# A change to a kernel

A Trainium2 kernel in raw Bass. Each change is traced through the code before it is run; then its result is given, and at the end why.

## The inputs

From the reference program:

~~~python
D_MODEL = 2048
BATCH = 1
SEQ = 256
DEPTH = 1
DEC_BATCH = 8
DEC_SEQ = 4
PAST_LEN = 2048
PAGE_SIZE = 128
N_META = 16
ATTN_WIDTH = D_MODEL // 2
N_HEADS = 8
HEAD_DIM = ATTN_WIDTH // N_HEADS
N_KV_HEADS = 4
ROT_DIM = HEAD_DIM // 4
N_IDX_HEADS = 8
IDX_DIM = 64
IDX_ROT_DIM = IDX_DIM // 4
TOPK_MAX = 256
POOL_WIDTH = D_MODEL - ATTN_WIDTH
POOL_WINDOWS = (2, 4, 8, 16)
POOL_GROUP = POOL_WIDTH // len(POOL_WINDOWS)
POOL_CTX = max(POOL_WINDOWS) - 1
MIX_WIDTH = ATTN_WIDTH + POOL_WIDTH
D_FF = 5632
CONV_WIDTH = 3
ROPE_THETA = 500000.0
Q_BLOCK = 128
LN_EPS = 1e-5
DEEPNORM_ALPHA = (2.0 * DEPTH) ** 0.25
DEEPNORM_BETA = (8.0 * DEPTH) ** -0.25
IN_SIZES = (N_HEADS * HEAD_DIM, N_KV_HEADS * HEAD_DIM, N_KV_HEADS * HEAD_DIM,
            N_IDX_HEADS * IDX_DIM, IDX_DIM, N_IDX_HEADS, POOL_WIDTH)
IN_WIDTH = sum(IN_SIZES)
IN_OFFSETS = tuple(int(o) for o in np.cumsum(IN_SIZES)[:-1])
kernel_name = "hymba_dsa_pool_convffn_deepnorm_step"
~~~

The reference program's inputs, by name, type and shape:

~~~text
x_prompt: float32 [1, 256, 2048]
x_sample: float32 [8, 4, 2048]
cache_k: float32 [1, 160, 128, 4, 128]
cache_v: float32 [1, 160, 128, 4, 128]
cache_idx_k: float32 [1, 160, 128, 64]
state_pool: float32 [1, 8, 15, 1024]
state_conv: float32 [1, 8, 2, 11264]
page_table: int32 [8, 16]
meta_tokens: float32 [16, 2048]
w_in: float32 [1, 2048, 3656]
w_pool: float32 [1, 4, 256, 256]
pool_scale: float32 [1, 1024]
w_out: float32 [1, 2048, 2048]
ln1_g: float32 [1, 2048]
ln1_b: float32 [1, 2048]
w_up: float32 [1, 2048, 11264]
conv_w: float32 [1, 3, 11264]
conv_b: float32 [1, 11264]
w_down: float32 [1, 5632, 2048]
ln2_g: float32 [1, 2048]
ln2_b: float32 [1, 2048]
~~~

## The kernel

This version passes the check below. Parts that the changes do not touch are left out, as marked.

~~~python
import numpy as np
import concourse.bass as bass
from concourse import mybir
from contextlib import ExitStack
D = 2048
META, SEQ, DB, DQ = 16, 256, 8, 4
TP = META + SEQ
TS = DB * DQ
T = TP + TS
NH, KVH, HD = 8, 4, 128
IH, ID = 8, 64
PAST, PAGE = 2048, 128
# ... lines 13 to 22 left out
ALPHA = 2.0 ** 0.25
SCALE = HD ** -0.5
NEG = float(np.finfo(np.float32).min)
FAR = 1.0e30
KB = D // 128
FB = DFF // 128
CK, CW = 2, 512
RING = 3
IKW = ID + IH
IQ0, IK0, Q0 = 0, 8, 10
KS, PS, VS = 26, 34, 50
MO, AO = 58, 74
NOUT = 4
UP0, NUP = 90, DFF // 256
DN0, NDN = UP0 + 8 * NUP, 4
DNC = FB // CK
END = DN0 + DNC * NDN
SL_IQ, SL_Q, SL_K, SL_P, SL_V, SL_M, SL_A, SL_UP = 0, 1, 3, 4, 6, 7, 11, 15
SL_DN = SL_UP + NUP
M0 = META - 2
NQ = T - M0
NY = T - META
PT = TP - M0
NW = NQ + 2
KR, VR, VP = 16, 16, 6
NSTEP, UNIT = 8, 4
SEG = 544
NSEG = 4 * SEG
P_EXT = CTX + TP + DB * (CTX + DQ)
PS0 = CTX + TP
P_OUT = PS0 - CTX
U_EXT = PT + DB * (2 + DQ) + 4
UO = PT + DB * (2 + DQ) - 2
PQ = ((14, 104, 66, 0), (64, 104, 168, 66), (168, 104, 272, 234))
KC = (0, 102, 200, 272)
NEW = T - KC[2]
TURNED = ((0, 66, 0, 50, 0), (66, 102, 0, 104, 50), (168, 66, 38, 66, 154),
          (234, 102, 0, 104, 220), (336, 98, 0, 104, 324), (434, 72, 32, 72, 428))
TURN = ((58, (0, 1)), (59, (2, 3)), (60, (4, 5)), (61, (6, 7)), (62, ()))
FILL = {0: (63, (8,)), 1: (None, (9,)), 2: (64, (10,)), 3: (None, (11,)), 4: (None, (12,)), 5: (None, (13,)),
# ... lines 63 to 69 stand in the diff
YS = 3
X1_AT = {5: (0,), 6: (1,), 7: (2, 3), 8: (4,), 9: (5,), 14: (6,), 15: (7,), 16: (8, 9), 17: (10,),
         22: (11,), 23: (12,), 24: (13, 14), 25: (15,)}
HFIRST = 34
def h_block(k):
    return (k + HFIRST) % FB
def slot_of(n):
    return n % RING
def loads(n):
    return n // RING + 1
def key_page(j):
    step, b, i = j // 16, j // UNIT % 4, j % UNIT
    return NPG * (4 * (step // 4) + b) + 4 * (step % 4) + i
def units_after(i):
    twice = (9, 12, 15, 18, 21, 25)
    if i < 3 or i == 7 or i > 29:
        return range(0)
    first = i - 3 - (i > 7) + sum(d < i for d in twice)
    return range(first, first + 1 + (i in twice))
def layer(nc, xT, w_iq, w_ik, w_in, w_out, w_up, w_down, kT_cache, v_cache, ik_cache, pages,
          pool_ctx, conv_ctx, w_pool, pool_scale, ln1, ln2, conv_p,
          ident_c, e8_c, sel_c, new_c, rope_c, count_c,
          yT, kT_out, vT_out, ikT_out, pT_out, cT_out):
    f32, f32r, i32 = mybir.dt.float32, mybir.dt.float32r, mybir.dt.int32
    ALU, ACT, AX = mybir.AluOpType, mybir.ActivationFunctionType, mybir.AxisListType
    at = [-(-nc.sbuf_base // 32) * 32]
    def region(size):
        start = at[0]
        at[0] += -(-size // 32) * 32
        return start
    def put(name, shape, dt=f32, where=None):
        if where is None:
            where = region(4 * int(np.prod(shape[1:])))
        return nc.alloc_sbuf_tensor_at(name, shape, dt, offset=where)
    xr = region(2 * KB * T * 4)
    x_hi = put("x_hi", [128, KB, T], f32r, xr)
    x_lo = put("x_lo", [128, KB, T], f32r, xr + KB * T * 4)
    p_tok = put("p_tok", [128, 2, 4, NPG, 32], f32, xr)
    p_new = put("p_new", [128, 2, 128], f32, xr + 2 * NPG * 512)
    v_ring_x = put("v_ring_x", [128, VR - VP, 512], f32, xr + 2 * NPG * 512 + 1024)
    ln_b = put("ln_b", [128, 9, NY], f32, xr)
    sq = put("sq", [128, KB, NQ], f32, xr + KB * T * 4)
# ... lines 112 to 115 left out
    ones = put("ones", [128, 128])
    ln1_sb = put("ln1_sb", [128, 2, KB])
    ln2_sb = put("ln2_sb", [128, 2, KB])
    psc = put("psc", [128, 8])
    tiny = put("tiny", [128, 16])
# ... lines 121 to 127 left out
    ln_s = put("ln_s", [128, 12])
# ... lines 129 to 138 left out
    x_raw = put("x_raw", [128, KB, T], f32, r1)
# ... lines 140 to 145 left out
    y_hi = put("y_hi", [128, KB, NW], f32r, r1)
    r2 = region(KB * T * 4)
# ... lines 148 to 150 left out
    k_ring = put("k_ring", [128, KR, 512], f32, r2 + 4 * KB * T - 2048 * KR)
    z1 = put("z1", [128, KB, T], f32, r2)
# ... lines 153 to 165 left out
    y_lo = put("y_lo", [128, KB, NW], f32r, r4)
# ... lines 167 to 171 left out
    ln_a = put("ln_a", [128, 5, NQ], f32, r4 + KB * NW * 4)
    assert r4 + KB * NW * 4 + 5 * NQ * 4 <= r5 + 2 * (PAST + TS) * 4
# ... lines 174 to 203 left out
    at[0] = second
    h_hi = put("h_hi", [128, FB, NY], f32r)
    h_lo = put("h_lo", [128, FB, NY], f32r)
# ... lines 207 to 214 left out
    z2 = put("z2", [128, KB, NY], f32, f2)
    assert f2 + KB * NY * 4 <= nc.sbuf_usable_end
    with ExitStack() as ctx:
        G = ctx.enter_context(nc.psum_tensor("G", [128, 4, 512], f32))
        A = ctx.enter_context(nc.psum_tensor("A", [128, 4, 512], f32))
        def sem(name):
            return ctx.enter_context(nc.semaphore(name))
# ... lines 222 to 257 left out
        squared, part_mm, part_a, part_b, total_mm = sem("squared"), sem("part_mm"), sem("part_a"), sem("part_b"), sem("total_mm")
# ... lines 259 to 261 left out
        mean_kept, var_done, sd_done, rstd_kept, rstd_mm = (
            sem("mean_kept"), sem("var_done"), sem("sd_done"), sem("rstd_kept"), sem("rstd_mm"))
# ... lines 264 to 343 left out
        def _(sp):
# ... lines 345 to 448 left out
            for k, n in [(k, 2) for k in range(0, KB - 2, 2)] + [(KB - 2, 1), (KB - 1, 1)]:
# ... lines 450 to 453 left out
                sp.dma_start(yT[:, k:k + n, META:T], z2[:, k:k + n, :]).then_inc(rows_out, 16)
            sp.wait_ge(rows_out, 16 * (4 + KB // 2))
        @block.tensor
        def _(pe):
# ... lines 458 to 461 left out
            def chunk(n, s, k0, first, last, rhs, width, between=None):
                c = slot_of(n)
                pe.wait_ge(lo_done, n + 1)
                for j in range(4):
                    if k0 == first and s:
                        pe.wait_ge(g_free, 4 * (s - 1) + j + 1)
                    for k in range(k0, k0 + CK):
                        o = CW * (k - k0) + 128 * j
                        xh, xl = rhs(k)
                        mm = three(G[:, j, 0:width], w_hi[:, c, o:o + 128], w_lo[:, c, o:o + 128], xh, xl,
# ... lines 472 to 474 left out
                    elif k0 + CK - 1 == last:
# ... lines 476 to 478 left out
            def chunk_by_block(n, s, k0, first, rhs, width, ready):
                c = slot_of(n)
                for k in range(k0, k0 + CK):
                    ready(k)
                    for j in range(4):
# ... lines 484 to 487 left out
                        mm = three(G[:, j, 0:width], w_hi[:, c, o:o + 128], w_lo[:, c, o:o + 128], xh, xl,
# ... lines 489 to 499 left out
            def keep_busy(count):
                for _ in range(count):
                    pe.matmul(A[:, 3, 0:128], ones[:], ones[:], start=True, stop=True)
# ... lines 503 to 509 left out
            for c in range(2, 8):
                pe.wait_ge(x_low, c + 1)
                chunk(c, SL_IQ, CK * c, 0, KB - 1, x_late, NQ)
# ... lines 513 to 519 left out
            for c in range(8):
                chunk(Q0 + c, SL_Q, CK * c, 0, KB - 1, x_late, NQ)
                if c == 5:
                    pe.wait_ge(consts_in, 96)
                    pe.wait_ge(ik_kept, 2)
                    for a in range(2):
                        t0 = PQ[1 + a][0]
                        pe.transpose(A[0:104, 1, IH * a:IH * a + IH], iw_t[:, t0:t0 + 104], ident[0:IH, 0:IH])
# ... lines 528 to 557 left out
            for c in range(8):
                chunk(Q0 + 8 + c, SL_Q + 1, CK * c, 0, KB - 1, x_late, NQ)
# ... lines 560 to 576 left out
            def prompt_index(h):
# ... lines 578 to 583 left out
                for t0, n, keys, col in PQ[1:]:
                    mm = pe.matmul(A[0:n, 1 + h % 2, col - PQ[1][3]:col - PQ[1][3] + keys], iq_t[o:o + 64, h // 2, t0:t0 + n],
# ... lines 586 to 634 left out
            for i in range(32):
# ... lines 636 to 646 left out
                chunk(n, s, CK * c, 0, KB - 1, x_all, T, mid)
# ... lines 648 to 687 left out
            def prompt_scores(n):
                if n % 2 == 0 and n:
                    pe.wait_ge(pa_lo, n)
                for t0, rows, keys, col in PQ:
                    mm = pe.matmul(A[0:rows, 0, col:col + keys], q_t[:, n, t0:t0 + rows], k_t[:, n // 2, 0:keys],
# ... lines 693 to 720 left out
            def value_turn(a):
                if a:
                    pe.wait_ge(v_kept, a)
                t0, t1 = (*KC[0:3], T)[a:a + 2]
                for h in range(KVH):
                    mm = pe.transpose(A[0:t1 - t0, 3, 128 * h:128 * h + 128], v_t[:, h, t0:t1], ident[:])
# ... lines 727 to 779 left out
            def m_chunk(n):
                c = (n - MO) % 4
                chunk(n, SL_M + (n - MO) // 4, 8 + CK * c, 8, KB - 1, mix_parts, NQ)
# ... lines 783 to 828 left out
            pe.wait_ge(sa_lo, 1)
            def shift_sum(z, last_slab, round_):
                pe.wait_ge(g_free, 4 * last_slab + 1)
                pe.matmul(A[:, 0, 0:z.shape[2]], ones[:], z[:, 0, :], start=True, stop=True).then_inc(shift_mm, 1)
            def first_sums():
                pe.wait_ge(g_free, 4 * SL_UP)
                for acc, src, ready, squares_done, bank in ((1, z1q, z_gathered, 0, 1), (2, sq, sq_gathered, KB, 2)):
                    pe.wait_ge(ready, 1)
                    if squares_done:
                        pe.wait_ge(squared, squares_done)
                    first = FIRST_GATHERED[acc - 1]
                    for k in range(first, 16):
                        q = 32 * (k % 4)
                        mm = pe.matmul(A[q:q + 32, bank, 0:NQ], ones[:, 0:32], ln_a[:, acc] if k == first else src[:, k, :],
                                       start=k < first + 4, stop=k >= 12)
                    mm.then_inc(part_mm, 1)
            def first_spread():
                for bank, part, kept in ((3, 3, part_a), (0, 4, part_b)):
                    pe.wait_ge(kept, 1)
                    pe.matmul(A[:, bank, 0:NQ], ones[:], ln_a[:, part, :], start=True, stop=True).then_inc(total_mm, 1)
            def sums(z, tmp, slab, round_):
                n = z.shape[2]
                pe.wait_ge(z_gathered, 1 + GATHERED)
                pe.wait_ge(sq_gathered, 1 + GATHERED)
                pe.matmul(A[0:32, 1, 0:n], ones[:, 0:32], tmp[:, 1, :], start=True, stop=False)
                pe.matmul(A[32:64, 2, 0:n], ones[:, 0:32], tmp[:, 2, :], start=True, stop=False)
                for q in range(4):
                    pe.wait_ge(g_free, 4 * (slab + 3) + q + 1)
                    mm = pe.matmul(A[32 * q:32 * q + 32, 1, 0:n], ones[:, 0:32], z[:, 12 + q, :], start=q != 0, stop=True)
                mm.then_inc(part_mm, 1)
                for q in range(4):
                    pe.wait_ge(squared, KB * round_ + 12 + q + 1)
                    mm = pe.matmul(A[32 * q:32 * q + 32, 2, 0:n], ones[:, 0:32], tmp[:, 5 + q, :], start=q != 1, stop=True)
                mm.then_inc(part_mm, 1)
            def warm(count):
                for _ in range(count):
                    pe.matmul(G[:, 0, 0:128], ones[:], ones[:], start=True, stop=True)
            def totals(tmp, n, round_):
                pe.wait_ge(part_a, round_ + 1)
                pe.matmul(A[:, 3, 0:n], ones[:], tmp[:, 3, :], start=True, stop=True).then_inc(total_mm, 1)
                for a in range(2):
                    pe.wait_ge((part_a, part_b)[a], round_ + 1)
                    for i, t0 in enumerate((0, 128, n - 128)):
                        mm = pe.matmul(A[:, 0, 4 * a + i:4 * a + i + 1], tmp[:, 3 + a, t0:t0 + 128], ones[:, 0:1],
                                       start=True, stop=True)
                mm.then_inc(total_mm, 1)
                warm(2)
                pe.wait_ge(rstd_kept, 2)
                for i, t0 in enumerate((0, 128, 256)):
                    m = min(128, n - t0)
                    mm = pe.matmul(A[:, 1, t0:t0 + m], ln_s[:, 6 + i:7 + i].to_broadcast([128, 128]), ident[:, 128 - m:128],
                                   start=True, stop=True)
                mm.then_inc(rstd_mm, 1)
            z1q = z1[:, :, M0:T]
            for s in range(NOUT):
                for c in range(4):
                    chunk(AO + 4 * s + c, SL_A + s, CK * c, 0, 7, mix_parts, NQ)
                    if s == 1 and c == 0:
                        shift_sum(z1q, SL_A, 0)
            def y_parts(k):
                return y_hi[:, k], y_lo[:, k]
            for i in range(YS):
                for c in range(8):
                    if i == 0:
                        pe.wait_ge(y_low, CK * c + CK + 1)
                    chunk(UP0 + 8 * i + c, SL_UP + i, CK * c, 0, KB - 1, y_parts, NW)
                    if i == 0 and c == 0:
                        first_sums()
                    if i == 0 and c == 1:
                        first_spread()
            for i in range(YS, NUP):
                for c in range(8):
                    if i == YS:
                        pe.wait_ge(x1_lo, CK * c + CK)
                    chunk(UP0 + 8 * i + c, SL_UP + i, CK * c, 0, KB - 1, x_late, NQ)
            for s in range(NDN):
                for c in range(DNC):
                    if s == 0 and c == 0:
                        pe.wait_ge(h_split, 2 * NUP - 2)
                    if s == 0 and c == (2 * NUP - 2) // CK:
                        pe.wait_ge(h_split, 2 * NUP)
                    chunk(DN0 + DNC * s + c, SL_DN + s, CK * c, 0, FB - 1, h_parts, NY)
                    if s == 1 and c == 2:
                        shift_sum(z2, SL_DN, 1)
            sums(z2, ln_b, SL_DN, 1)
            totals(ln_b, NY, 1)
        @block.gpsimd
        def _(pool):
            PL = mybir.EngineType.Pool
            pool.memset(ones[:], 1.0).then_inc(preset, 1)
            pool.memset(tiny[:], EPS).then_inc(preset, 1)
# ... lines 920 to 936 left out
            for i, (t0, n, keys, col) in enumerate(PQ):
                view = p_score[0:n, col:col + keys]
                pool.affine_select(out=view, in_=view, pattern=[[-1, keys]], compare_op=ALU.is_ge,
                                   fill=NEG if i else -FAR, base=t0, channel_multiplier=1).then_inc(p_causal, 1)
# ... lines 941 to 948 left out
            def centre(z, tmp, blocks, round_):
                pool.wait_ge(mean_kept, round_ + 1)
                for k in blocks:
                    pool.tensor_tensor(z[:, k], z[:, k], tmp[:, 0], ALU.subtract).then_inc(centred, 1)
            def gather(z, tmp):
                for k in range(1, 12):
# ... lines 955 to 960 left out
                    pool.tensor_tensor(tmp[:, 1], z[:, 0] if k == 1 else tmp[:, 1], z[:, k], ALU.add).then_inc(z_gathered, 1)
                    pool.wait_ge(squared, KB + k + 1)
                    if k > 1:
                        pool.wait_ge(sq_gathered, k)
                    pool.tensor_tensor(tmp[:, 2], tmp[:, 5] if k == 1 else tmp[:, 2], tmp[:, 5 + k % 4],
                                       ALU.add).then_inc(sq_gathered, 1)
# ... lines 967 to 976 left out
            pool.wait_ge(y_low, KB + 1)
            centre(z1[:, :, M0:T], ln_a, CENTRE[0], 0)
# ... lines 979 to 994 left out
            for k in range(KB):
                pool.tensor_tensor(z2[:, k], x_hi[:, k, META:T].bitcast(f32), x_lo[:, k, META:T].bitcast(f32),
                                   ALU.add).then_inc(residual, 1)
            gather(z2, ln_b)
            centre(z2, ln_b, CENTRE[1], 1)
        @block.scalar
        def _(act):
# ... lines 1002 to 1044 left out
            for j in range(4):
                wait_tile(act, SL_IQ, j, IK0 - 1)
                act.activation(iq_t[:, j, M0:T], G[:, j, 0:NQ], ACT.Copy).then_inc(g_free, 1)
# ... lines 1048 to 1063 left out
            act.activation(wtok[0:104].rearrange("p a h -> p (a h)"), A[0:104, 1, 0:16], ACT.Copy,
                           scale=w_scale).then_inc(wtok_kept, 1)
# ... lines 1066 to 1072 left out
            def keep_q(s, last):
                for j in range(4):
                    wait_tile(act, s, j, last)
                    act.activation(q_t[:, 4 * (s - SL_Q) + j, M0:T], G[:, j, 0:NQ], ACT.Copy).then_inc(g_free, 1)
# ... lines 1077 to 1099 left out
            def keep_p(s, m0, last):
                for j in range(4):
# ... lines 1102 to 1104 left out
                    act.activation(p_ext[:, m0 + j, CTX:CTX + TP], G[:, j, 0:TP], ACT.Copy).then_inc(act_own, 1)
                    act.activation(samples(p_ext[:, m0 + j, PS0:P_EXT], CTX + DQ, CTX, DQ),
                                   G[:, j, TP:T].rearrange("p (b q) -> p b q", q=DQ), ACT.Copy).then_inc(g_free, 1)
# ... lines 1108 to 1111 left out
            def keep_exp(g):
                act.wait_ge(s_top, g + 1)
                act.activation(s_all[:, g, :], s_all[:, g, :], ACT.Exp, bias=stat[:, 12 + g:13 + g], scale=SCALE,
                               accum_out=stat[:, 14 + g:15 + g]).then_inc(s_exp, 1)
            def keep_map(g):
                if g == 0:
                    act.wait_ge(k_used, 30)
                for m in (2 * g, 2 * g + 1):
                    act.wait_ge(pool_mm, m + 1)
                    act.activation(m_hi[:, m, M0:T], A[:, 2 + m % 2, 0:NQ], ACT.Copy, scale=psc[:, m:m + 1]).then_inc(m_high, 1)
            for i in range(32):
# ... lines 1123 to 1138 left out
                if i == 7:
                    for j in range(4):
                        wait_tile(act, SL_K, j, last)
                        act.activation(k_t[:, j], G[:, j, 0:T], ACT.Copy).then_inc(g_free, 1)
                if i in (15, 23):
                    keep_p(SL_P + (i - 15) // 8, (i - 15) // 2, last)
                if i == 31:
                    for j in range(4):
                        wait_tile(act, SL_V, j, last)
                        act.activation(v_t[:, j], G[:, j, 0:T], ACT.Copy).then_inc(g_free, 1)
# ... lines 1149 to 1184 left out
            def keep_mix(g):
                act.wait_ge(o_read, 5 * (g + 1))
                act.wait_ge(s_rsum, 1)
                act.activation(o_mix[:, g, :], A[:, 3, 128 * g:128 * g + 128], ACT.Copy,
                               scale=stat[:, 16 + g:17 + g]).then_inc(mix_kept, 1)
            for i, (f, units) in enumerate(TURN):
# ... lines 1191 to 1197 left out
                if i == 3:
                    act.wait_ge(pn_t, 1)
                    act.wait_ge(preset, 9)
                    act.activation(p_new[0:NEW].rearrange("p g t -> p (g t)"), A[0:NEW, 0, 0:256], ACT.Copy,
                                   scale=is_new[0:NEW, 0:1]).then_inc(pn_kept, 1)
# ... lines 1203 to 1216 left out
            for n in range(NH):
                act.wait_ge(pa_m, n + 1)
                for i, (t0, rows, keys, col) in enumerate(PQ):
                    act.activation(prob[0:rows, col:col + keys], prob[0:rows, col:col + keys], ACT.Exp,
                                   bias=tiny[0:rows, 3 + i:4 + i], scale=SCALE,
                                   accum_out=tiny[0:rows, 6 + i:7 + i]).then_inc(pa_e, 1)
# ... lines 1223 to 1228 left out
                fill(6 * p + 2 * h + 1)
                if h:
                    act.wait_ge(pa_o, p + 1)
                    act.activation(a_hi[:, 2 * p:2 * p + 2, M0:M0 + 154], A[:, 0, 0:308].rearrange("p (h c) -> p h c", h=2),
                                   ACT.Copy).then_inc(pa_hi, 1)
                    act.activation(a_hi[:, 2 * p:2 * p + 2, M0 + 154:TP], A[:, 1, 0:208].rearrange("p (h c) -> p h c", h=2),
                                   ACT.Copy).then_inc(pa_hi, 1)
                    fill(6 * p + 4)
                    fill(6 * p + 5)
            keep_mix(1)
            hi(74)
            act.wait_ge(sa_t, 1)
            act.activation(a_hi[:, :, TP:T].rearrange("p m (g c) -> p g m c", g=2),
                           A[:, 2, 0:256].rearrange("p (g m c) -> p g m c", g=2, m=NH), ACT.Copy).then_inc(sa_hi, 1)
            hi(75)
            def keep_shift(tmp, round_):
                act.wait_ge(shift_mm, round_ + 1)
                if round_:
                    act.wait_ge(residual, KB)
                act.activation(tmp[:, 0], A[:, 0, 0:tmp.shape[2]], ACT.Copy, scale=1.0 / 128).then_inc(shift_kept, 1)
            def first_squares(g):
                for k in range(4 * g, 4 * g + 4):
                    if g == 0:
                        act.wait_ge(shifted, k + 1)
                    else:
                        act.wait_ge(g_free, 4 * SL_A + k + 1)
                    act.activation(sq[:, k], z1q[:, k], ACT.Square).then_inc(squared, 1)
            def scaled_high(g):
                for k in range(4 * g, 4 * g + 4):
                    act.activation(y_hi[:, k, 0:NQ], z1q[:, k], ACT.Copy, scale=ln1_sb[:, 0, k:k + 1]).then_inc(y_high, 1)
            def x1_high(k):
                act.wait_ge(scaled, k + 1)
                act.activation(x_hi[:, k, M0:T], z1q[:, k], ACT.Identity, bias=ln1_sb[:, 1, k:k + 1]).then_inc(x1_hi, 1)
            def squares(g):
                if g:
                    act.wait_ge(sq_gathered, 4 * g)
                for q in range(4):
                    if g == 0:
                        act.wait_ge(shifted, 4 + q + 1)
                    else:
# ... lines 1269 to 1280 stand in the diff
                    act.wait_ge(scaled, KB + k + 1)
                    act.activation(z2[:, k], z2[:, k], ACT.Identity, scale=ln2_sb[:, 0, k:k + 1],
                                   bias=ln2_sb[:, 1, k:k + 1]).then_inc(normed, 1)
            z1q = z1[:, :, M0:T]
            for f in range(AO, UP0):
                hi(f + 2)
                if f == AO + 4:
                    keep_shift(ln_a, 0)
                if f in (AO + 7, AO + 9, AO + 13):
                    first_squares((f - AO - 5) // 4)
                if f == AO + 3:
                    act.activation(y_hi[:, :, NQ:NW].rearrange("p k c -> p c k"), ln1_sb[:], ACT.Copy).then_inc(y_high, 1)
                if f in (AO + 8, AO + 10, AO + 14):
                    scaled_high((f - AO - 6) // 4)
                if f == AO + 13:
                    act.activation(tiny[:, 14:15], tiny[:, 15:16], ACT.Sqrt)
            first_squares(3)
            scaled_high(3)
            hi(UP0 + 2)
            hi(UP0 + 3)
            act.wait_ge(part_mm, 1)
            act.activation(ln_a[:, 3], A[:, 1, 0:NQ], ACT.Copy).then_inc(part_a, 1)
            hi(UP0 + 4)
            act.wait_ge(total_mm, 1)
            act.activation(ln_a[:, 0], A[:, 3, 0:NQ], ACT.Copy, scale=1.0 / (32 * D)).then_inc(mean_kept, 1)
            act.wait_ge(var_done, 1)
            act.activation(ln_a[:, 2], ln_a[:, 1], ACT.Sqrt, bias=tiny[:, 15:16]).then_inc(sd_done, 1)
            for c in range(5, 10):
                for k in X1_AT[c]:
                    x1_high(k)
                hi(UP0 + c)
            def keep_gb(i):
                for j in range(4):
                    wait_tile(act, SL_UP + i, j, UP0 + 8 * i + 7)
                    act.activation(w_gb[:, j], G[:, j, NQ:NW], ACT.Copy).then_inc(gb_kept, 1)
            def keep_up(i):
                for j in range(4):
                    if i < YS:
                        act.wait_ge(u_ready, i * 4 + (j + 1))
                    else:
# ... lines 1321 to 1324 left out
                    if i < YS:
                        act.activation(u_ext[:, j, 0:PT], conv[:, j, 0:PT], ACT.Identity, scale=-1.0,
                                       bias=w_gb[:, j, 1:2]).then_inc(act_own, 1)
                        act.activation(samples(u_ext[:, j, PT:PT + 6 * DB], 2 + DQ, 2, DQ),
                                       conv[:, j, PT:NQ].rearrange("p (b q) -> p b q", q=DQ), ACT.Identity, scale=-1.0,
                                       bias=w_gb[:, j, 1:2]).then_inc(u_kept, 1)
                    else:
                        act.activation(u_ext[:, j, 0:PT], G[:, j, 0:PT], ACT.Copy).then_inc(act_own, 1)
                        act.activation(samples(u_ext[:, j, PT:PT + 6 * DB], 2 + DQ, 2, DQ),
                                       G[:, j, PT:NQ].rearrange("p (b q) -> p b q", q=DQ), ACT.Copy).then_inc(g_free, 1)
            def first_tap(i, j):
# ... lines 1336 to 1344 left out
                act.activation(conv[:, j, 0:UO], u_ext[:, j, 0:UO], ACT.Identity,
                               scale=cp_sb[:, t, 0:1], bias=cp_sb[:, t, 3:4]).then_inc(conv_a, 1)
# ... lines 1347 to 1349 left out
            def gate_high(i):
# ... lines 1351 to 1353 left out
                act.activation(h_hi[:, p:p + 2, SEQ:NY].rearrange("p j (b q) -> p j b q", q=DQ),
# ... lines 1355 to 1382 left out
            for n in range(DN0 + 6, END):
                hi(n)
                c = n - DN0 - DNC
                if c == 6:
                    keep_shift(ln_b, 1)
# ... lines 1388 to 1391 left out
                if c == 2 * DNC + 6:
                    squares(2)
                    act.activation(tiny[:, 14:15], tiny[:, 15:16], ACT.Sqrt)
# ... lines 1395 to 1397 left out
        def _(dve):
            own = [0]
            def then(ins):
                own[0] += 1
                ins.then_inc(dve_own, 1)
                dve.wait_ge(dve_own, own[0])
            def x_rest(c):
                dve.wait_ge(x_high, c + 1)
                dve.tensor_tensor(x_lo[:, CK * c:CK * c + CK].rearrange("p k t -> p (k t)"),
                                  x_raw[:, CK * c:CK * c + CK].rearrange("p k t -> p (k t)"),
                                  x_hi[:, CK * c:CK * c + CK].rearrange("p k t -> p (k t)").bitcast(f32),
                                  ALU.subtract).then_inc(x_low, 1)
            def lo(n):
# ... lines 1411 to 1413 left out
                dve.tensor_tensor(w_lo[:, c, 0:width], raw[:, c, 0:width], w_hi[:, c, 0:width].bitcast(f32),
                                  ALU.subtract).then_inc(lo_done, 1)
            def rope(x, table, mask, done):
# ... lines 1417 to 1421 left out
                dve.tensor_tensor(x, x, swap[0:p, o:T], ALU.add).then_inc(done, 1)
# ... lines 1423 to 1439 left out
            dve.tensor_tensor(x_lo[:, 0], x_raw[:, 0], x_hi[:, 0].bitcast(f32), ALU.subtract).then_inc(half_x_lo, 1)
            dve.wait_ge(half_w_hi, 1)
            dve.tensor_tensor(w_lo[:, 0, 0:CW], raw[:, 0, 0:CW], w_hi[:, 0, 0:CW].bitcast(f32),
                              ALU.subtract).then_inc(half_w_lo, 1)
            dve.wait_ge(x_high, 1)
            dve.tensor_tensor(x_lo[:, 1], x_raw[:, 1], x_hi[:, 1].bitcast(f32), ALU.subtract).then_inc(x_low, 1)
            dve.wait_ge(hi_done, 1)
            dve.tensor_tensor(w_lo[:, 0, CW:2 * CW], raw[:, 0, CW:2 * CW], w_hi[:, 0, CW:2 * CW].bitcast(f32),
                              ALU.subtract).then_inc(lo_done, 1)
            dve.wait_ge(half_x_hi, 2)
            dve.tensor_tensor(x_lo[:, 2], x_raw[:, 2], x_hi[:, 2].bitcast(f32), ALU.subtract).then_inc(half_x_lo, 1)
            dve.wait_ge(half_w_hi, 2)
            dve.tensor_tensor(w_lo[:, 1, 0:CW], raw[:, 1, 0:CW], w_hi[:, 1, 0:CW].bitcast(f32),
                              ALU.subtract).then_inc(half_w_lo, 1)
            dve.wait_ge(x_high, 2)
            dve.tensor_tensor(x_lo[:, 3], x_raw[:, 3], x_hi[:, 3].bitcast(f32), ALU.subtract).then_inc(x_low, 1)
            dve.wait_ge(hi_done, 2)
            dve.tensor_tensor(w_lo[:, 1, CW:2 * CW], raw[:, 1, CW:2 * CW], w_hi[:, 1, CW:2 * CW].bitcast(f32),
                              ALU.subtract).then_inc(lo_done, 1)
# ... lines 1459 to 1463 left out
            with nc.allow_low_precision(reason="sums of one 1 and zeros"):
                then(dve.tensor_reduce(msum[:, 0:32], ident[:].rearrange("p (b c) -> p c b", b=4), AX.X, ALU.add))
# ... lines 1466 to 1506 left out
            dve.tensor_tensor(sc[96:128, 512:SEG], sc[96:128, 512:SEG], new_sb[96:128, 1], ALU.add).then_inc(s_new, 1)
            lo(27)
            def windows(m):
# ... lines 1510 to 1513 left out
                for lv in range(m // 2 + 1):
                    s, b = 2 ** lv, 2 ** (lv + 1) - 1
                    then(dve.tensor_tensor(win[:, lv % 2, b:P_EXT], a[:, b:P_EXT], a[:, b - s:P_EXT - s], ALU.add))
                    a = win[:, lv % 2]
                then(dve.scalar_tensor_tensor(out=pooled[:, m, M0:TP], in0=a[:, CTX + M0:CTX + TP], scalar=1.0 / w,
                                              in1=x[:, CTX + M0:CTX + TP], op0=ALU.mult, op1=ALU.subtract))
                if w > M0 + 1:
                    o = win[:, (lv + 1) % 2, 0:16]
                    then(dve.tensor_tensor(o[:, M0:16], a[:, CTX + M0:CTX + 16], cnt[:, m // 2, M0:16], ALU.mult))
                    then(dve.tensor_tensor(pooled[:, m, M0:16], o[:, M0:16], x[:, CTX + M0:CTX + 16], ALU.subtract))
                dve.scalar_tensor_tensor(out=pooled[:, m, TP:T].rearrange("p (b q) -> p b q", q=DQ),
                                         in0=samples(a[:, PS0:P_EXT], CTX + DQ, CTX, DQ), scalar=1.0 / w,
                                         in1=samples(x[:, PS0:P_EXT], CTX + DQ, CTX, DQ),
                                         op0=ALU.mult, op1=ALU.subtract).then_inc(windowed, 1)
# ... lines 1528 to 1533 left out
            def top_mask(src, buf, k):
                p, width = src.shape
                c = tiny[0:p, :]
                then(dve.tensor_scalar(buf, src, top8[0:p, 7:8], 0.0, ALU.is_gt, ALU.add, accum_out=c[:, 0:1]))
                then(dve.tensor_scalar(c[:, 1:2], c[:, 0:1], -1.0, float(k), ALU.mult, ALU.add))
# ... lines 1539 to 1541 left out
                then(dve.tensor_tensor_scan(cs, src, src, 0.0, ALU.add, ALU.max))
                then(dve.scalar_tensor_tensor(out=src, in0=cs, scalar=c[:, 1:2], in1=src, op0=ALU.is_le, op1=ALU.mult))
                then(dve.tensor_tensor(src, src, buf, ALU.add))
                then(dve.tensor_scalar(src, src, FAR, -FAR, ALU.mult, ALU.add))
# ... lines 1546 to 1553 left out
            def index_head(h):
                dve.wait_ge(p_relu, h + 1)
                for i in range(2):
# ... lines 1557 to 1560 left out
                    else:
                        dve.wait_ge(p_acc, h)
                        ins = dve.scalar_tensor_tensor(out=view, in0=part, scalar=w, in1=view, op0=ALU.mult, op1=ALU.add)
# ... lines 1564 to 1567 left out
            def count(value, op, it):
                dve.tensor_scalar(junk[:], sc[:], value, 0.0, op, ALU.add, accum_out=tally[:, 0:1]).then_inc(counted, 1)
# ... lines 1570 to 1575 left out
            def mask_add(k):
# ... lines 1577 to 1580 left out
                dve.tensor_tensor_reduce(part, A[:, bank, :], part, 1.0, NEG, ALU.add, ALU.max,
                                         stat[:, 5 * g + k % 4:5 * g + k % 4 + 1]).then_inc(mask_added, 1)
            def new_add():
                dve.wait_ge(new_rep, 1)
                for g in range(2):
                    part = s_all[:, g, PAST:PAST + TS]
                    ins = dve.tensor_tensor_reduce(part, A[:, 2, TS * g:TS * g + TS], part, 1.0, NEG, ALU.add, ALU.max,
# ... lines 1588 to 1596 left out
            def keep_m(s, last):
                for j in range(4):
# ... lines 1599 to 1604 left out
                    dve.scalar_tensor_tensor(out=z1[:, k, M0:T], in0=x_m[j][:], scalar=ALPHA, in1=G[:, j, 0:NQ],
                                             op0=ALU.mult, op1=ALU.add).then_inc(g_free, 1)
            def map_rest(g):
                for m in (2 * g, 2 * g + 1):
                    dve.wait_ge(m_high, m + 1)
                    dve.scalar_tensor_tensor(out=m_lo[:, m, M0:T], in0=A[:, 2 + m % 2, 0:NQ], scalar=psc[:, m:m + 1],
                                             in1=m_hi[:, m, M0:T].bitcast(f32), op0=ALU.mult,
                                             op1=ALU.subtract).then_inc(m_split, 1)
            for i in range(32):
# ... lines 1614 to 1624 left out
                if i == 4:
                    dve.wait_ge(totalled, 1)
                    then(dve.tensor_scalar(flag, tot, float(TOPK_S), None, ALU.is_ge))
                    then(dve.tensor_scalar(sign, flag, 2.0, -1.0, ALU.mult, ALU.add))
                    then(dve.tensor_scalar(need, flag, float(2 * TOPK_S - NSEG - 1), float(NSEG + 1 - TOPK_S),
                                           ALU.mult, ALU.add))
# ... lines 1631 to 1651 left out
                if i == 20:
                    dve.wait_ge(totalled, 33)
                    then(dve.tensor_scalar(left, tot, -1.0, float(TOPK_S), ALU.mult, ALU.add))
                    dve.tensor_scalar(sc[:], sc[:], thr, 0.0, ALU.is_equal, ALU.add,
                                      accum_out=tally[:, 0:1]).then_inc(counted, 1)
                    dve.wait_ge(counted, 34)
                    then(dve.tensor_tensor_scan(ties[:], sc[:], sc[:], 0.0, ALU.add, ALU.max))
                    dve.wait_ge(totalled, 34)
                    then(dve.tensor_tensor(left, left, tot, ALU.subtract))
                    then(dve.scalar_tensor_tensor(out=sc[:], in0=ties[:], scalar=left, in1=sc[:], op0=ALU.is_le, op1=ALU.mult))
                    then(dve.tensor_tensor(sc[:], sc[:], junk[:], ALU.add))
                    dve.tensor_scalar(mask[:], sc[:], FAR, -FAR, ALU.mult, ALU.add).then_inc(s_masked, 1)
# ... lines 1664 to 1706 left out
            for i, (f, units) in enumerate(TURN):
# ... lines 1708 to 1716 left out
                if i == 2:
# ... lines 1718 to 1720 left out
                    for r in range(2):
                        then(dve.tensor_reduce(pick[:, :, 12 + 16 * r:16 + 16 * r],
                                               ident[:].rearrange("p (j h r q) -> p r h q j", j=4, h=KVH, r=2)[:, r],
                                               AX.X, ALU.add))
# ... lines 1725 to 1727 left out
            def prompt_soft(n):
# ... lines 1729 to 1731 left out
                for i, (t0, rows, keys, col) in enumerate(PQ):
                    then(dve.tensor_tensor_reduce(prob[0:rows, col:col + keys], A[0:rows, 0, col:col + keys],
                                                  p_score[0:rows, col:col + keys], 1.0, NEG, ALU.add, ALU.max,
                                                  tiny[0:rows, i:i + 1]))
                dve.tensor_scalar(tiny[0:104, 3:6], tiny[0:104, 0:3], -SCALE, None, ALU.mult).then_inc(pa_m, 1)
                dve.wait_ge(pa_e, 3 * n + 3)
                then(dve.reciprocal(tiny[0:104, 9:12], tiny[0:104, 6:9]))
                for i, (t0, rows, keys, col) in enumerate(PQ):
                    ins = dve.tensor_scalar(prob[0:rows, col:col + keys], prob[0:rows, col:col + keys],
                                            tiny[0:rows, 9 + i:10 + i], None, ALU.mult)
                ins.then_inc(pa_n, 1)
            def fill(i):
                f, _ = FILL[i]
                if f is not None:
                    lo(f + 2)
                    if f % 4 == 1:
                        keep_m(SL_M + (f - MO) // 4, f)
            for p in range(NH // 2):
                for h in range(2):
                    prompt_soft(2 * p + h)
                    fill(6 * p + 2 * h)
                    fill(6 * p + 2 * h + 1)
                for e, (c0, c1) in enumerate(((0, 154), (154, PT))):
                    dve.wait_ge(pa_hi, 2 * p + e + 1)
                    dve.tensor_tensor(a_lo[:, 2 * p:2 * p + 2, M0 + c0:M0 + c1],
                                      A[:, e, 0:2 * (c1 - c0)].rearrange("p (h c) -> p h c", h=2),
                                      a_hi[:, 2 * p:2 * p + 2, M0 + c0:M0 + c1].bitcast(f32),
                                      ALU.subtract).then_inc(pa_lo, 1)
                fill(6 * p + 4)
                fill(6 * p + 5)
            lo(74)
            dve.wait_ge(sa_hi, 1)
            dve.tensor_tensor(a_lo[:, :, TP:T].rearrange("p m (g c) -> p g m c", g=2),
                              A[:, 2, 0:256].rearrange("p (g m c) -> p g m c", g=2, m=NH),
                              a_hi[:, :, TP:T].rearrange("p m (g c) -> p g m c", g=2).bitcast(f32),
                              ALU.subtract).then_inc(sa_lo, 1)
            keep_m(SL_M + 3, 73)
            lo(75)
            z1q = z1[:, :, M0:T]
            def unshift(z, tmp, round_):
                dve.wait_ge(shift_kept, round_ + 1)
# ... lines 1773 to 1797 stand in the diff
                        dve.tensor_scalar(z2[:, k - 1], z2[:, k - 1], ln2_sb[:, 0, k - 1:k], ln2_sb[:, 1, k - 1:k],
                                          ALU.mult, ALU.add).then_inc(normed_dve, 1)
            def scaled_low(k):
                dve.wait_ge(y_high, k + 2)
                dve.scalar_tensor_tensor(out=y_lo[:, k, 0:NQ], in0=z1q[:, k], scalar=ln1_sb[:, 0, k:k + 1],
                                         in1=y_hi[:, k, 0:NQ].bitcast(f32), op0=ALU.mult,
                                         op1=ALU.subtract).then_inc(y_low, 1)
            def x1_scale(k):
                if k:
                    dve.wait_ge(centred, k)
                dve.scalar_tensor_tensor(out=z1q[:, k], in0=z1q[:, k], scalar=ln1_sb[:, 0, k:k + 1], in1=A[:, 1, 0:NQ],
                                         op0=ALU.mult, op1=ALU.mult).then_inc(scaled, 1)
            def x1_rest(k):
                dve.wait_ge(x1_hi, k + 1)
                dve.scalar_tensor_tensor(out=x_lo[:, k, M0:T], in0=z1q[:, k], scalar=ln1_sb[:, 1, k:k + 1],
                                         in1=x_hi[:, k, M0:T].bitcast(f32), op0=ALU.add,
                                         op1=ALU.subtract).then_inc(x1_lo, 1)
            def unshift_partial(k):
                dve.wait_ge(shift_kept, 1)
                dve.wait_ge(g_free, 4 * SL_A)
                dve.tensor_tensor(z1q[:, k], z1q[:, k], ln_a[:, 0], ALU.subtract).then_inc(prepared, 1)
            def add_up(src, acc, blocks, done):
                for k in blocks:
                    ins = dve.tensor_tensor(ln_a[:, acc], src[:, 0] if k == 1 else ln_a[:, acc], src[:, k], ALU.add)
                    if k == FIRST_GATHERED[acc - 1]:
                        ins.then_inc(done, 1)
                    else:
                        then(ins)
            dve.wait_ge(g_free, 4 * SL_A)
            for f in range(AO, UP0):
                lo(f + 2)
                if f == AO + 4:
                    dve.wait_ge(y_high, 1)
                    dve.tensor_tensor(y_lo[:, :, NQ:NW].rearrange("p k c -> p c k"), ln1_sb[:],
                                      y_hi[:, :, NQ:NW].rearrange("p k c -> p c k").bitcast(f32),
                                      ALU.subtract).then_inc(y_low, 1)
                if f == AO + 5:
                    for k in range(4, 8):
                        unshift_partial(k)
                if f == AO + 6:
                    unshift(z1q, ln_a, 0)
# ... lines 1839 to 1857 left out
                if f % 4 == 1:
                    s = (f - AO) // 4
                    for j in range(4):
# ... lines 1861 to 1864 left out
                        dve.tensor_tensor(z1q[:, k], G[:, j, 0:NQ], z1q[:, k], ALU.add).then_inc(g_free, 1)
# ... lines 1866 to 1876 left out
            dve.wait_ge(part_mm, 2)
            dve.tensor_copy(ln_a[:, 4], A[:, 2, 0:NQ]).then_inc(part_b, 1)
            lo(UP0 + 4)
            dve.wait_ge(mean_kept, 1)
            then(dve.tensor_tensor(ln_a[:, 1], ln_a[:, 0], ln_a[:, 0], ALU.mult))
            dve.wait_ge(total_mm, 2)
            dve.scalar_tensor_tensor(out=ln_a[:, 1], in0=A[:, 0, 0:NQ], scalar=1.0 / (32 * D), in1=ln_a[:, 1],
                                     op0=ALU.mult, op1=ALU.subtract).then_inc(var_done, 1)
            then(dve.tensor_tensor(z1q[:, 0], z1q[:, 0], ln_a[:, 0], ALU.subtract))
            dve.wait_ge(sd_done, 1)
# ... lines 1887 to 1899 left out
            def tap(i, j, w):
                t = 2 * i + j % 2 + FB * (j // 2)
                return dve.scalar_tensor_tensor(out=conv[:, j, 0:UO], in0=u_ext[:, j, w:w + UO],
                                                scalar=cp_sb[:, t, w:w + 1], in1=conv[:, j, 0:UO],
                                                op0=ALU.mult, op1=ALU.add)
# ... lines 1905 to 1908 left out
            def put_norm_in(i):
                if i:
                    dve.wait_ge(gated_done, i)
                for j in range(4):
                    wait_tile(dve, SL_UP + i, j, UP0 + 8 * i + 7)
                    dve.wait_ge(gb_kept, i * 4 + (j + 1))
                    dve.scalar_tensor_tensor(out=conv[:, j, 0:NQ], in0=ln_a[:, 0], scalar=w_gb[:, j, 0:1], in1=G[:, j, 0:NQ],
                                             op0=ALU.mult, op1=ALU.subtract).then_inc(g_free, 1)
# ... lines 1917 to 1926 left out
            def gate_low(i):
# ... lines 1928 to 1932 left out
                dve.tensor_tensor(hl[:, :, 0:SEQ], gated[:, :, 0:SEQ], hh[:, :, 0:SEQ],
                                  ALU.subtract).then_inc(h_split, 1)
                dve.tensor_tensor(hl[:, :, SEQ:NY].rearrange("p j (b q) -> p j b q", q=DQ),
                                  gated[:, :, PT:PT + 6 * DB].rearrange("p j (b q) -> p j b q", q=6)[:, :, :, 0:DQ],
                                  hh[:, :, SEQ:NY].rearrange("p j (b q) -> p j b q", q=DQ),
                                  ALU.subtract).then_inc(h_split, 1)
# ... lines 1939 to 1958 left out
            def residual_shift(k):
                dve.wait_ge(shift_kept, 2)
                dve.wait_ge(residual, k + 1)
                dve.scalar_tensor_tensor(out=z2[:, k], in0=z2[:, k], scalar=ALPHA, in1=ln_b[:, 0],
                                         op0=ALU.mult, op1=ALU.subtract).then_inc(prepared, 1)
            done = DN0 + 6
            for s in range(NDN):
                end = DN0 + DNC * (s + 1)
                for n in range(done, min(end + 2, END)):
                    lo(n)
                    c = n - DN0 - DNC
                    if c == 7:
                        unshift(z2, ln_b, 1)
# ... lines 1972 to 1975 left out
                for j in range(4):
                    k = 4 * s + j
                    wait_tile(dve, SL_DN + s, j, end - 1)
                    if s == 0:
                        dve.wait_ge(residual, k + 1)
                        dve.scalar_tensor_tensor(out=z2[:, k], in0=z2[:, k], scalar=ALPHA, in1=G[:, j, 0:NY],
                                                 op0=ALU.mult, op1=ALU.add).then_inc(g_free, 1)
                    else:
                        dve.wait_ge(prepared, 12 + k - 3)
                        dve.tensor_tensor(z2[:, k], G[:, j, 0:NY], z2[:, k], ALU.add).then_inc(g_free, 1)
# ... lines 1986 to 2012 left out
def kernel(x_prompt, x_sample, cache_k, cache_v, cache_idx_k, state_pool, state_conv, page_table,
# ... lines 2014 to 2024 left out
    x = np.concatenate([a["meta_tokens"], a["x_prompt"][0], a["x_sample"].reshape(TS, D)])
# ... lines 2026 to 2034 left out
    ins = dict(
        xT=by_channel(x).reshape(128, KB * T), w_iq=chunks(wi[:, iq])[0],
        w_ik=np.ascontiguousarray(wi[:, ik].reshape(KB, 128, IKW).transpose(1, 0, 2)).reshape(128, 2, 8 * IKW),
# ... lines 2038 to 2050 left out
    outs = dict(yT=(128, KB, T), kT_out=(128, KVH, T), vT_out=(128, KVH, T), ikT_out=(ID, T),
# ... lines 2052 to 2065 left out
    return (yy[META:TP][None].copy(), yy[TP:].reshape(DB, DQ, D).copy(),
# ... lines 2067 to 2070 left out
~~~

## The check

Each version is built for the chip and then run in the instruction-level simulator with its race detector on. The run must end, and the outputs must be finite and agree with the reference within bounds. A version can fail by a data race, a semaphore race, a deadlock, NaN or inf, wrong values, a read of memory that it has not written, or a refusal by the build. The simulator fills memory that was never written with NaN and refuses most reads of bytes that still belong to an earlier tile. The race detector takes semaphore waits and drains, with what follows from them, as order. Queue order serves between TensorE's matmuls and transposes, except in the row-tile case below; on another engine it does not order a compute instruction's write after an earlier compute instruction's read, whatever the distance. It also counts as data races, when nothing orders them, two engines on one PSUM bank and 32-partition quadrant, reads included; two matmuls from different row tiles of one tiling mode into one bank and quadrant; and two Pool instructions in which different Q7 cores both read or both write the same 16 partitions, the cores being counted from each operand's start partition. A wait on an engine's compute instruction covers its earlier compute instructions. Most reads of SBUF or PSUM bytes last written under another tensor's name are refused, padding included.

## Change 1, to the kernel above

~~~diff
--- before.py
+++ after.py
@@ -63,7 +63,8 @@
         6: (65, (14,)), 7: (None, (15,)), 8: (66, (16,)), 9: (None, (17,)), 10: (None, (18,)), 11: (67, (19,)),
         12: (68, (20,)), 13: (None, (21,)), 14: (69, (22,)), 15: (None, (23,)), 16: (None, (24,)), 17: (None, (25,)),
         18: (70, (26,)), 19: (None, (27,)), 20: (71, (28,)), 21: (None, (29, 30)), 22: (None, (31,)), 23: (None, ())}
-CENTRE = (range(1, KB), tuple(k for k in range(3, KB) if k != 7))
+BY_DVE = (0, 1, 2, 3, 7)
+CENTRE = (range(1, KB), tuple(k for k in range(KB) if k not in BY_DVE))
 AFFINE = (4, 10, 14)
 GATHERED = 11
 FIRST_GATHERED = (8, 4)
@@ -1269,12 +1270,12 @@
                         act.wait_ge(g_free, 4 * (SL_DN + g) + q + 1)
                     act.activation(ln_b[:, 5 + q], z2[:, 4 * g + q], ACT.Square).then_inc(squared, 1)
             def second_norm():
-                act.wait_ge(part_mm, 3)
-                act.activation(ln_b[:, 3], A[:, 1, 0:NY], ACT.Copy).then_inc(part_a, 1)
+                act.wait_ge(part_mm, 4)
+                act.activation(ln_b[:, 4], A[:, 2, 0:NY], ACT.Copy).then_inc(part_b, 1)
                 act.wait_ge(total_mm, 3)
                 act.activation(ln_b[:, 0], A[:, 3, 0:NY], ACT.Copy, scale=1.0 / (32 * D)).then_inc(mean_kept, 1)
                 act.wait_ge(var_done, 2)
-                act.activation(ln_s[:, 3:6], ln_s[:, 0:3], ACT.Sqrt, bias=tiny[:, 15:16]).then_inc(sd_done, 1)
+                act.activation(ln_s[:, 3:6], ln_s[:, 0:3], ACT.Sqrt, bias=tiny[:, 15:16], scale=1.0 / (32 * D)).then_inc(sd_done, 1)
                 for k in range(KB):
                     if k in AFFINE:
                         continue
@@ -1773,25 +1774,27 @@
                 for k in range(4):
                     dve.tensor_tensor(z[:, k], z[:, k], tmp[:, 0], ALU.subtract).then_inc(shifted, 1)
             def second_norm():
-                dve.wait_ge(part_mm, 4)
-                dve.tensor_copy(ln_b[:, 4], A[:, 2, 0:NY]).then_inc(part_b, 1)
-                dve.wait_ge(mean_kept, 2)
-                then(dve.tensor_tensor(z2[:, 0], z2[:, 0], ln_b[:, 0], ALU.subtract))
+                def centre(k):
+                    then(dve.scalar_tensor_tensor(out=z2[:, k], in0=A[:, 3, 0:NY], scalar=-1.0 / (32 * D), in1=z2[:, k],
+                                                  op0=ALU.mult, op1=ALU.add))
+                dve.wait_ge(part_mm, 3)
+                dve.tensor_copy(ln_b[:, 3], A[:, 1, 0:NY]).then_inc(part_a, 1)
+                dve.wait_ge(total_mm, 3)
+                centre(BY_DVE[0])
+                centre(BY_DVE[1])
                 dve.wait_ge(total_mm, 4)
-                then(dve.tensor_scalar(ln_s[:, 0:3], A[:, 0, 0:3], 1.0 / (32 * D), None, ALU.mult))
-                then(dve.tensor_tensor(ln_s[:, 0:3], ln_s[:, 0:3], ln_s[:, 0:3], ALU.mult))
-                dve.scalar_tensor_tensor(out=ln_s[:, 0:3], in0=A[:, 0, 4:7], scalar=1.0 / (32 * D), in1=ln_s[:, 0:3],
-                                         op0=ALU.mult, op1=ALU.subtract).then_inc(var_done, 1)
-                then(dve.tensor_tensor(z2[:, 1], z2[:, 1], ln_b[:, 0], ALU.subtract))
+                then(dve.scalar_tensor_tensor(out=ln_s[:, 0:3], in0=A[:, 0, 0:3], scalar=1.0 / (32 * D), in1=A[:, 0, 0:3],
+                                              op0=ALU.mult, op1=ALU.mult))
+                dve.tensor_tensor(ln_s[:, 0:3], A[:, 0, 4:7], ln_s[:, 0:3], ALU.subtract).then_inc(var_done, 1)
+                centre(BY_DVE[2])
                 dve.wait_ge(sd_done, 2)
                 dve.reciprocal(ln_s[:, 6:9], ln_s[:, 3:6]).then_inc(rstd_kept, 1)
-                then(dve.tensor_tensor(z2[:, 2], z2[:, 2], ln_b[:, 0], ALU.subtract))
+                centre(BY_DVE[3])
+                centre(BY_DVE[4])
                 dve.wait_ge(rstd_mm, 1)
                 for k in range(KB):
                     if k in CENTRE[1]:
                         dve.wait_ge(centred, len(CENTRE[0]) + CENTRE[1].index(k) + 1)
-                    elif k > 2:
-                        then(dve.tensor_tensor(z2[:, k], z2[:, k], ln_b[:, 0], ALU.subtract))
                     dve.tensor_tensor(z2[:, k], z2[:, k], A[:, 1, 0:NY], ALU.mult).then_inc(scaled, 1)
                     if k - 1 in AFFINE:
                         dve.wait_ge(scaled, KB + k)
~~~

### Trace

1. Hunks in order.
- Constants: `BY_DVE = (0, 1, 2, 3, 7)` is new, and `CENTRE[1]` is now every block of 16 outside it.
- ACT `second_norm`: waits for `part_mm` 4, copies bank 2 to `ln_b[:, 4]`, and increments `part_b`. The Sqrt over `ln_s[:, 0:3]` gains `scale=1.0 / (32 * D)`. Its copy of `A[:, 3, 0:NY]` to `ln_b[:, 0]` stays.
- DVE `second_norm`: waits for `part_mm` 3, copies bank 1 to `ln_b[:, 3]`, and increments `part_a`. The local `centre(k)` reads `A[:, 3, 0:NY]`. The `mean_kept` wait is gone. The variance takes two instructions on bank 0. The in-loop subtraction is gone.

2. Block ownership. `CENTRE[1]` was (3, 4, 5, 6, 8..15), 12 blocks; it is now (4, 5, 6, 8..15), 11 blocks. `CENTRE[0]` has 15. The DVE waits are 15 + index + 1: k=4 waits for 16, k=8 for 19, k=15 for 26. Pool issues 15 + 11 = 26 increments. Blocks 0, 1, 2, 3 and 7 are each centred once, by `centre(BY_DVE[0])` to `centre(BY_DVE[4])`. The sets are disjoint and cover 16. `AFFINE` (4, 10, 14) stays within Pool's centred blocks. The count agrees.

3. Swapped partial copies. Do PE's operands still match? `sums` increments `part_mm` to 3 after the bank 1 matmuls and to 4 after the bank 2 matmuls. `totals` waits for `part_a` 2, then multiplies `tmp[:, 3, :]`, which DVE now writes just before that increment. For a=1 it waits for `part_b` 2 and reads `tmp[:, 4, ...]`, now written by ACT before `part_b`. Data and signals moved together. In round 0 `part_a` came from ACT and `part_b` from DVE. Can a round-1 increment of `part_a` by DVE stand in for ACT's round-0 one? DVE's comes behind `part_mm` 3, which PE reaches only after `first_spread` waited for both at 1. Each value has one source.

4. Is DVE's reading of bank 1 concurrent with another engine on it? PE is then on bank 2 and ACT later on bank 2. The next bank 1 write is the rstd matmul, behind `rstd_kept` 2, which follows DVE's copy. ACT's bank 2 read follows `part_mm` 4, PE's last write there. Both banks are clean.

5. Does PE's bank 0 or bank 3 write lose an order that ACT's `part_a` used to give? ACT's earlier bank 0 read is `keep_shift`; its `shift_kept` 2 is awaited by DVE in `unshift`, before this part. PE also waited for ACT's `squared` 32, issued after `keep_shift` and the round-0 bank 3 read. Those are ordered.

6. `z2[:, 0]` is overwritten by DVE while ACT's Square may still read? DVE now waits for `part_mm` 3, earlier than before, but the overwrite also needs `total_mm` 3. PE reaches that matmul only after `pe.wait_ge(squared, KB * round_ + 12 + q + 1)` with q=3, i.e. 32. Pool's gathers are covered by the `z_gathered` and `sq_gathered` waits in `sums`. Closed for blocks 0, 1, 2, 3 and 7.

7. Who touches bank 3 after `total_mm` 3? ACT: `act.wait_ge(total_mm, 3)`, then `act.activation(ln_b[:, 0], A[:, 3, 0:NY], ACT.Copy, ...)`. DVE: `dve.wait_ge(total_mm, 3)`, then `centre(0)` with `in0=A[:, 3, 0:NY]`, then `centre(1)`. `A` is [128, 4, 512] fp32, so index 3 is one 2 KiB bank, and both engines span all four quadrants.
Does any semaphore separate them? ACT's copy increments `mean_kept`; the DVE wait for `mean_kept` 2 was removed, and only Pool's `centre` waits for it. On ACT's side the preceding wait is `part_mm` 4, from PE, and no DVE increment after `centre(0)` is awaited before the copy; `var_done` 2 is awaited only after it. In the other direction, DVE's `total_mm` 3 comes from PE, which for that matmul needed `part_a` (DVE) and earlier squares, not ACT's copy. So `centre(0)` and `centre(1)` are unordered against ACT's read.
The Trainium skill's PSUM page says that ScalarE and VectorE reads of one bank and quadrant at the same time raise a collision and return wrong data, and the check counts reads. This pair is a bank conflict.

8. The later `centre(2)` follows `total_mm` 4, which needs `part_b` 2, and ACT issues that before its bank 3 copy. That gives no order either. `centre(3)` and `centre(4)` follow `sd_done` 2, which ACT issues after the copy, so these two are ordered.

9. Variance arithmetic: S1·S1/(32D), then S2 minus it, then Sqrt with scale 1/(32D) and the bias: S2/(32D) − (S1/(32D))². Algebraically this is the old value. `centre` gives z − S/(32D), also right.

10. Operand legality. `scalar_tensor_tensor(out=ln_s[:, 0:3], in0=A[:, 0, 0:3], ..., in1=A[:, 0, 0:3], ...)` has two tensor inputs in PSUM. The Trainium skill's PSUM page allows VectorE at most one; the second is read as zeros without an error. On the chip the mean-square term would vanish. The page reports no refusal, and whether the builder has its own check cannot be seen. The following `tensor_tensor` and `centre` each have one PSUM input, which is legal.

11. Weighing. The bank 3 overlap of ACT's mean copy with DVE's first centrings has no ordering edge on any schedule, so the race detector should report it. The double PSUM input is a second fault: it would give wrong variance, or a refusal at build if the builder checks it. Since no printed line shows such a refusal, the forecast is a data race on PSUM bank 3, with a build refusal as the main alternative.

Verdict before the run: it fails with a data race (chance of passing: 3 in 100).

### Result

The version was refused by the build.

~~~text
AssertionError: scalar_tensor_tensor: in0 and in1 cannot both be in PSUM; an instruction reads at most one non-scalar input from PSUM (copy one to SBUF first)
  line 2060, in kernel: layer(nc, *args)
  line 1398, in layer: @block.vector
  line 1990, in _: second_norm()
  line 1786, in second_norm: then(dve.scalar_tensor_tensor(out=ln_s[:, 0:3], in0=A[:, 0, 0:3], scalar=1.0 / (32 * D), in1=A[:, 0, 0:3],
~~~

## Trying a fix

Step 10 found the refused instruction: line 1786 of the message names `A[:, 0, 0:3]` as both `in0` and `in1`. One factor must come from SBUF. Step 7's bank 3 pair also remains, so DVE must await ACT's copy through `mean_kept` 2 before `centre(BY_DVE[0])`.

~~~diff
--- before.py
+++ after.py
@@ -1780,9 +1780,10 @@
                 dve.wait_ge(part_mm, 3)
                 dve.tensor_copy(ln_b[:, 3], A[:, 1, 0:NY]).then_inc(part_a, 1)
-                dve.wait_ge(total_mm, 3)
+                dve.wait_ge(mean_kept, 2)
                 centre(BY_DVE[0])
                 centre(BY_DVE[1])
                 dve.wait_ge(total_mm, 4)
-                then(dve.scalar_tensor_tensor(out=ln_s[:, 0:3], in0=A[:, 0, 0:3], scalar=1.0 / (32 * D), in1=A[:, 0, 0:3],
+                then(dve.tensor_copy(ln_s[:, 0:3], A[:, 0, 0:3]))
+                then(dve.scalar_tensor_tensor(out=ln_s[:, 0:3], in0=A[:, 0, 0:3], scalar=1.0 / (32 * D), in1=ln_s[:, 0:3],
                                               op0=ALU.mult, op1=ALU.mult))
                 dve.tensor_tensor(ln_s[:, 0:3], A[:, 0, 4:7], ln_s[:, 0:3], ALU.subtract).then_inc(var_done, 1)
~~~

The copy leaves one PSUM input, and the product is still S1·S1/(32D). `mean_kept` 2 follows ACT's bank 3 read and `total_mm` 3, so DVE's five centrings are ordered. No cycle arises: ACT's copy needs DVE only for `part_a` 2, which is issued earlier. The square may run in place, since `then` waits between the steps. The remaining risk is an order in left-out lines that the swapped partial copies disturb; it looks small. Chance of passing: 90 in 100.

The patched version passed the check.

The run confirms both edits together, neither alone; the patched version was not run on a chip. The patch cures both faults and gives up the overlap of ACT's mean copy with the first two centrings. "DVE must await" is one choice: ACT's copy could instead wait for DVE's first three centrings. "needs DVE only for `part_a` 2" is false: `sums` also waits for DVE's `g_free` increments, likewise issued earlier.

## Why change 1 failed

The builder allows an instruction one non-scalar input from PSUM, as its message states; the Trainium skill's PSUM page gives VectorE the same limit for tensor inputs. Before the change, `tensor_scalar` brought the sum into `ln_s`, and it was squared there. For bank 3, the check counts two engines' reads of one bank and quadrant as a race when nothing orders them; centring from `ln_b[:, 0]`, behind the `mean_kept` wait, had kept DVE off it.

On a chip. The build refuses this version, so no program exists and nothing reaches a chip.

The trace in hindsight. Step 10 found the deciding line and the rule, but added that "The page reports no refusal", and step 11 ranked the fault below the bank 3 race because no printed line shows a builder check. A rule on an instruction's operands is the kind a builder can test when the instruction is made, and the check lists refusals by the build. A refusal there comes before any race can be seen, so the order in step 11 was the wrong way round.

The race of steps 7 and 8 stands on the printed lines, but no run showed it: the build refused the failing version, and the patched version has the `mean_kept` 2 wait ahead of all five centrings. Step 8 writes `centre(4)` for the call `centre(BY_DVE[4])`, which centres block 7; block 4 is centred by Pool.

To carry over. When a change adds a VectorE instruction or alters the operands of one, list the memory of each of its non-scalar inputs. Two in PSUM are refused by this builder, and that refusal comes before any race the same change may hold.
